# A change to a kernel

A Trainium2 kernel in raw Bass. Each change is traced through the code before it is run; then its result is given, and at the end why.

## The inputs

From the reference program:

~~~python
D_MODEL = 1024
BATCH = 1
SEQ = 256
DEPTH = 2
N_A_LAYERS = DEPTH // 2
N_B_LAYERS = DEPTH - N_A_LAYERS
D_FF = 4 * D_MODEL
NORM_EPS = 1e-6
CHUNK = 128
SGU_WIDTH = D_MODEL
SGU_GROUPS = 8
SGU_GROUP_DIM = SGU_WIDTH // SGU_GROUPS
N_HEADS = 16
N_KV_HEADS = 4
HEADS_PER_GROUP = N_HEADS // N_KV_HEADS
HEAD_DIM = D_MODEL // N_HEADS
CMP_BLOCK = 32
CMP_STRIDE = 16
CMP_HIDDEN = 4 * HEAD_DIM
SEL_BLOCK = 64
N_SELECT = 16
WINDOW = 512
Q_BLOCK = 16
N_BRANCH = 3
FORCE_SCORE = 1e4
DEPTH_2 = 1
GRID_W = 64
CTX_LEN = 256
D_MIX = D_MODEL
GLA_WIDTH = D_MIX // 2
GLA_HEADS = 4
GLA_DV = GLA_WIDTH // GLA_HEADS
GLA_DK = GLA_DV // 2
GLA_QK = GLA_HEADS * GLA_DK
GLA_LOWRANK = 16
GLA_TAU = 16.0
GLA_CHUNK = 64
SC_WIDTH = D_MIX - GLA_WIDTH
D_FF_2 = 2816
EPS = 1e-6
COL_K = 0
COL_V = COL_K + GLA_QK
COL_AF = COL_V + GLA_WIDTH
COL_AB = COL_AF + GLA_LOWRANK
COL_Q = COL_AB + GLA_LOWRANK
COL_OG = COL_Q + GLA_QK
COL_SB = COL_OG + GLA_WIDTH
COL_SC = COL_SB + SC_WIDTH
def setup_inputs(seed=0):
    out = dict(first_inputs(seed))
    for name, value in second_inputs(seed + 1).items():
        if name != "x":
            out[name + "_2"] = value
    return out
def setup_inputs(seed=0):
    import zlib
    import numpy as np
    out = dict(_drawn_inputs(seed))
    spreads = {}
    factors = {'a_ln_b': 3.484,
     'cmp_b1': 5.343,
     'cmp_b2': 3.077,
     'ctx_2': 3.372,
     'b_ada_2': 4.681,
     'g_post_mix_2': 3.356,
     'g_post_ffn_2': 3.361,
     'b_af_2': 5.338,
     'b_ab_2': 5.387,
     'g_head_2': 8.0,
     'b_sc_2': 32.502,
     'b_cf_2': 8.0}
    for name, (base, spread) in spreads.items():
        noise = np.random.default_rng([zlib.crc32(name.encode()), seed]).standard_normal(out[name].shape)
        drawn = base * np.exp(spread * noise) if base else spread * noise
        out[name] = jnp.asarray(drawn.astype(out[name].dtype))
    for name, factor in factors.items():
        out[name] = (out[name] * factor).astype(out[name].dtype)
    return out
~~~

## The kernel

This version passes the check below. Parts that the changes do not touch are left out, as marked.

~~~python
import concourse.bass as bass
from concourse import mybir
F32 = mybir.dt.float32
F32R = mybir.dt.float32r
BF16 = mybir.dt.bfloat16
I8 = mybir.dt.int8
ALU = mybir.AluOpType
ACT = mybir.ActivationFunctionType
AX = mybir.AxisListType
P = 128
T = 256
D = 1024
KT = D // P
# ... lines 14 to 30 left out
        self.bank = []
# ... lines 32 to 34 left out
    def m(self, src, mids=1, width=CH):
        self.nm.append(len(self.src))
        self.um.append(len(self.bank))
        self.mids(mids)
        self.kind.append("M")
        self.order.append(len(self.nm) - 1)
        self.width.append(width)
        self.parts.append(1)
        self.src.append(src)
        return len(self.nm) - 1
# ... lines 45 to 56 left out
    def last_use(self, bank, before=None):
        n = len(self.bank) if before is None else before
        return max([v + 1 for v in range(n) if self.bank[v] == bank], default=0)
def cols(w, c0, n=256):
    return w.rearrange("(k p) n -> p k n", p=P)[:, :, c0:c0 + n]
def rows(w, r0, n=2):
    return w.rearrange("(k p) n -> p k n", p=P)[:, r0:r0 + n, :]
def build(nc, I, out, upto="ffn2"):
# ... lines 65 to 67 left out
    pl = Plan()
    ada_w = {0: I["ada_w"][0], 1: I["ada_w"][1], 2: I["w_ada_2"][0], "kv": I["kv_ada_w"]}
    BATCH = [(0, 0), (0, 0), (0, 2048), (0, 3072), (1, 0), (0, 5120), ("kv", 0), (1, 2048), (2, 0), (1, 3072), (2, 0), (1, 5120),
# ... lines 71 to 90 left out
    def ada_load():
        a = len(pl.na)
        b = max(v for v in range(15) if FIRST[v] <= a)
        w, c0 = BATCH[b]
        i = a - FIRST[b]
        w = ada_w[w].rearrange("(k p) n -> p k n", p=P)
        if b in (S0X, S0):
            c0 = 512 * (b == S0)
            pl.a([w[:, 2 * i:2 * i + 2, 1024 * s + c0:1024 * s + c0 + 512] for s in range(2)], b)
        elif b in GATES:
            pl.a(w[:, 2 * i:2 * i + 2, c0:c0 + 1024], b)
        else:
            i = row_tile(b, i)
            pl.a(w[:, i:i + 1, c0:c0 + 2048], b)
# ... lines 105 to 108 left out
    if has("gmlp"):
        M_V, M_U, M_AO = [], [], []
        for j in range(12):
# ... lines 112 to 118 left out
            elif j < 8:
                M_U.append(pl.m(cols(I["a_w_in"][0], 256 * (j - 4))))
# ... lines 121 to 123 left out
    M_FF = {}
    FF_ADA = {0: [2, 2, 1, 2, 1, 2, 1, 2, 1, 2, 1, 2, 1, 2, 2, 0], 1: [2, 1, 1, 1, 1, 1, 1, 1, 1, 1, 1, 1, 1, 1, 1, 0]}
    FF_ENDS = {0: {4: S1, 7: G0B, 12: SKV, 14: G1A}, 1: {2: G1B, 6: G2A, 14: S2B}}
    def ends_at(f, c):
        return FF_ENDS[f].get(c)
    def ffn_loads(f):
# ... lines 130 to 141 stand in the diff
        pl.restart()
        kv_cols = lambda j: cols(I["kv_w"], 256 * j)
        M_KC = pl.m(kv_cols(0))
        ada_loads(4)
        M_VC, M_KS = [pl.m(kv_cols(j)) for j in (1, 2)]
        late = []
        q_cols = [(cols(I["b_w_in"][0], 256 * c), 1, CH) for c in range(4)]
        for n, (src, mids, width) in enumerate([(kv_cols(j), 1, CH) for j in (4, 3, 5)] + q_cols[0:1] +
                                               [(rows(I["cmp_w1"][j], 8 * c, 8), 0, CH) for j in range(2) for c in range(2)] +
                                               q_cols[1:2] + [(cols(I["b_w_in"][0], 1024, 48), 1, 384)] + q_cols[2:4]):
# ... lines 152 to 156 left out
        M_Q, M_CW, M_GT = [late[3], late[8], *late[10:12]], [late[4:6], late[6:8]], late[9]
# ... lines 158 to 161 left out
    if has("gla"):
        pl.restart()
        w2 = I["w_in_2"][0]
        M_K2 = pl.m(cols(w2, 0), 2)
        pl.bank[-1] = ADA_BANK
        M_AL = pl.m(cols(w2, 768, 128), 2, 1024)
# ... lines 168 to 171 left out
        M_Q2 = pl.m(cols(w2, 800))
        M_SC = [pl.m(cols(w2, 2080 + 256 * j)) for j in range(2)]
        M_SX = [pl.m(cols(w2, 2592 + 256 * j)) for j in range(2)]
        M_SB = [pl.m(cols(w2, 1568 + 256 * j)) for j in range(2)]
        M_OG = [pl.m(cols(w2, 1056 + 256 * j)) for j in range(2)]
# ... lines 177 to 180 left out
    if has("ffn2"):
# ... lines 182 to 185 left out
        M_UP[0], M_GA[0] = pl.m(cols(wup, 0), 0), pl.m(cols(wup, FF2), 0)
        for c in range(CF):
            if c + 1 < CF:
                M_UP[c + 1] = pl.m(cols(wup, 256 * (c + 1)), 0)
                M_GA[c + 1] = pl.m(cols(wup, FF2 + 256 * (c + 1)), 0)
# ... lines 191 to 200 left out
    def sb(name, shape, dt=F32, off=None):
        size = 1
        for s in shape[1:]:
            size *= s
        size *= {F32: 4, F32R: 4, BF16: 2, I8: 1}[dt]
        return nc.alloc_sbuf_tensor_at(name, shape, dt, offset=take(size) if off is None else off)
# ... lines 207 to 211 left out
    hcat = sb("hcat", [P, KT, 2, T], F32R)
    hh, hl = hcat[:, :, 0, :], hcat[:, :, 1, :]
    oK = take(16384)
    gcat = sb("gcat", [P, KT, 2, T], F32R, oK)
    gh, gl = gcat[:, :, 0, :], gcat[:, :, 1, :]
    oS = take(24576)
    yg = sb("yg", [P, 2, D], F32, oS)
    diag2 = sb("diag2", [P, 2, KT, P], F32R, oS)
    diag2_att = sb("diag2_att", [P, 2, KT, P], F32R, oK + 8192)
    t32 = sb("t32", [P, KT, T], F32, oS + 8192)
    h32 = sb("h32", [P, KT, T], F32, oS + 16384)
    gain = sb("gain", [P, D], F32, oS + 16384)
# ... lines 224 to 236 left out
    coef = sb("coef", [P, 14, KT])
    coef2 = sb("coef2", [P, 2, KT], F32R)
    csil = sb("csil", [P, 24])
    cpad = sb("cpad", [P, 2, KT, 32])
# ... lines 241 to 275 left out
    lr = r("lr", [P, 4, 2])
    rK = region(oK, oK + 16384)
    v_tm = rK("v_tm", [P, 2, D])
    u_fm = rK("u_fm", [P, KT, T])
    vrow = sb("vrow", [P, 6, P], F32, oS + 16384)
# ... lines 281 to 286 stand in the diff
    r = region(oP, LIMIT - 8192)
    kc = r("kc", [P, NG, NCP + T])
    kw = r("kw", [P, NG, T])
    HD1 = HD + 1
    v_s = r("v_s", [P, 2, NG, HD1])
# ... lines 292 to 311 left out
    qT = sb("qT", [P, KT, T], F32, oK)
    pp = [sb("pp_even", [P, 2, 768], F32, oK + 8192), sb("pp_odd", [P, 2, 768], F32, oS + 16384)]
    bsh = [sb(f"bsh{j}", [P, NG, T], F32, oS + 8192 + 4096 * j) for j in range(2)]
    pts = sb("pts", [P, 2, 1024], F32, oS + 8192)
    rS = region(oS, oS + 8192)
# ... lines 317 to 320 left out
    rS = region(oS + 16384, oS + 24576)
# ... lines 322 to 325 left out
    bw = [sb(f"bw{j}", [P, 2 * 16 * WIN + P - WIN], F32R, (oS, oK + 8192)[j]) for j in range(2)]
# ... lines 327 to 342 left out
    ctx_tm = sb("ctx_tm", [P, 2, D], F32, oS)
# ... lines 344 to 354 left out
    rS = region(oS, oS + 24576)
# ... lines 356 to 363 left out
    o2 = sb("o2", [P, 4, T], F32, oS + 16384)
    o4 = sb("o4", [P, 4, T], F32, oS + 20480)
# ... lines 366 to 372 left out
    banks = nc.alloc_psum_tensor("bank", [P, 8 * 512], F32)
    ps = [banks[:, 512 * i:512 * i + 512] for i in range(8)]
    def four(buf, slot):
        return buf[:, slot, 0:1024].rearrange("p (k a c) -> p k a c", a=4, c=32)
    def four_times(buf, slot):
        return four(buf, slot)[:, :, 0:1, :].broadcast_to([P, KT, 4, 32])
    sems = {}
    def sem(name):
        if name not in sems:
            sems[name] = nc.alloc_semaphore(name)
        return sems[name]
    raw_full = [sem(f"raw_full{i}") for i in range(RAW)]
    s_hi, s_lo, s_mm = sem("hi_ready"), sem("lo_ready"), sem("chunk_multiplied")
    s_ada, s_mac, s_sum = sem("ada_multiplied"), sem("ada_added"), sem("ada_partitions_summed")
    s_row, s_col, s_read, s_mod = sem("ada_rows_copied"), sem("ada_columns_ready"), sem("ada_columns_read"), sem("mod_ready")
    s_mid = sem("mid_evacuated")
# ... lines 389 to 396 left out
    BIAS = [C_ADAB + {0: 0, 1: 48, "kv": 96, 2: 112}[w] + c0 // P for w, c0 in BATCH]
# ... lines 398 to 408 left out
    s_yb, s_sqy, s_yg, s_x = sem("y_bank_complete"), sem("y_squares"), sem("y_times_gain"), sem("x_ready")
    s_sqx, s_xd, s_xT = sem("x_squares"), sem("norm_diagonal"), sem("x_normed_and_transposed")
    s_t, s_hh, s_h = sem("modulated"), sem("h_hi_ready"), sem("h_ready")
    s_diag, s_gmm, s_gain = sem("gain_diagonal"), sem("gain_rows_multiplied"), sem("gain_rows_ready")
    s_v, s_root = sem("half_of_the_squares"), sem("roots_ready")
# ... lines 414 to 419 stand in the diff
    s_bsh = [sem("k_cmp_shifted"), sem("v_cmp_shifted")]
    s_kcp, s_asm, s_aw = sem("keys_doubled"), sem("attention_masks_ready"), sem("cmp_weights_loaded")
    s_blk, s_hid, s_w2, s_kv = sem("cmp_blocks_split"), sem("cmp_hidden"), sem("cmp_second"), sem("keys_values_ready")
    s_gtT, s_gexp = sem("gates_turned"), sem("gates_exponentials")
    s_S, s_Sev, s_cx, s_nb, s_exp = (sem("scores"), sem("scores_evacuated"), sem("cmp_scores_shifted"), sem("max_ready"),
# ... lines 425 to 441 left out
    s_cm, s_cvh, s_cv, s_msr = sem("conv_multiplied"), sem("conv_high_ready"), sem("conv_split"), sem("gla_mean_squares_read")
    s_l4, s_r4 = sem("gla_mean_squares_logged"), sem("gla_rsqrt_guess")
    s_o4, s_o2, s_ms4, s_gs = sem("gla_heads_done"), sem("gla_squares"), sem("gla_mean_squares"), sem("gla_out_split")
    s_ue, s_tap, s_sil, s_fa, s_chi, s_cact = (sem("conv_input_ready"), sem("taps_added"), sem("conv_silu"),
                                               sem("conv_gated"), sem("conv_hi"), sem("conv_act_ready"))
# ... lines 447 to 453 stand in the diff
    def part(qt, br):
        return slice(PART[qt, br], PART[qt, br] + P * (qt + 1))
    def score_psum(hp, qt, br):
        c0 = [P * qt, (NCP + P) * qt + NCP][br == 0]
        return ps[2 * hp + br][:, c0:c0 + P * (qt + 1)]
    cmp_psum = banks[:, 0:2048].rearrange("p (h b) -> p h b", h=2)[:, :, 0:2 * (NCP + P)]\
        .rearrange("p h (t n) -> p h t n", t=2)[:, :, :, 0:NCP]
    def o_psum(qt, h, br):
        c0 = (3 * (h % 2) + br) * HD1
        return ps[6 + qt][:, c0:c0 + HD1]
# ... lines 464 to 480 left out
    def gain_diagonal(u):
        return diag2_att if u == U_ATT else diag2
# ... lines 483 to 485 left out
    with block:
# ... lines 487 to 529 left out
        def _(act):
# ... lines 531 to 562 left out
            def hi(m):
                full(act, pl.nm[m])
                if m >= SPL:
                    act.wait_ge(s_mm, m - SPL + 1)
                w = pl.width[m]
                if has("gla") and m == M_AL:
                    act.activation(four(whi, m % SPL), four_times(raw, pl.nm[m] % RAW), ACT.Copy).then_inc(s_hi, 1)
                    return
                act.activation(whi[:, m % SPL, 0:w], raw[:, pl.nm[m] % RAW, 0:w], ACT.Copy).then_inc(s_hi, 1)
# ... lines 572 to 575 left out
            def ada_row(b):
# ... lines 577 to 579 left out
                act.activation(stage[:, :], ps[ADA_BANK][:, :], ACT.Copy).then_inc(s_row, 1)
            def gain_row(u, half):
                act.wait_ge(s_gmm, 2 * u + half + 1)
                if u:
                    act.wait_ge(s_x, 4 * u)
                act.activation(gain[:, 512 * half:512 * half + 512], ps[GAIN_BANKS[u][half]][:, :], ACT.Copy).then_inc(s_gain, 1)
# ... lines 586 to 593 left out
            def y_squares(u, m, tt):
                for i in (2 * tt, 2 * tt + 1):
                    if i < 3:
                        act.wait_ge(s_yb, 3 * u + i + 1)
                    else:
                        act.wait_ge(s_mm, m + 1)
                    act.activation(junk[i], ps[i][:, :], ACT.Square, accum_out=ssy[:, tt, i % 2:i % 2 + 1]).then_inc(s_sqy, 1)
                act.wait_ge(s_sqy, 4 * u + 2 * tt + 2)
                root_of(ssy, tt)
            def x_squares(u, tt):
                for i in (2 * tt, 2 * tt + 1):
# ... lines 605 to 608 left out
                    act.activation(junk[i], x[:, tt, 512 * (i % 2):512 * (i % 2) + 512], ACT.Square,
# ... lines 610 to 620 left out
            def ctx_squares():
                act.wait_ge(s_ctx, 16)
                for i in range(4):
                    act.activation(junk[i], ctx_tm[:, i // 2, 512 * (i % 2):512 * (i % 2) + 512], ACT.Square,
                                   accum_out=ssc[:, i // 2, i % 2:i % 2 + 1]).then_inc(s_sqc, 1)
            def modulate(o, c, shift, transposed, banks=X_BANKS, kts=range(KT)):
# ... lines 627 to 646 left out
            if has("gmlp"):
                for j in range(2):
                    m = M_V[2 + j]
                    act.wait_ge(s_mm, m + 1)
                    for tt in range(2):
                        act.activation(v_tm[:, tt, 512 * j:512 * j + 512], ps[V_BANKS[j][tt]][:, :], ACT.Gelu_apprx_tanh).then_inc(s_mid, 1)
                    splits(m + 4)
                for j in range(4):
# ... lines 655 to 657 left out
                    act.wait_ge(s_mm, m + 1)
                    act.activation(u_fm[:, 2 * j:2 * j + 2, :], ps[pl.bank[pl.um[m]]][:, :].rearrange("p (k t) -> p k t", t=T),
                                   ACT.Gelu_apprx_tanh).then_inc(s_mid, 1)
                    splits(min(m + 4, M_AO[0] + 1))
                    if j == 0:
                        for b in range(2):
                            act.wait_ge(s_wsT, b + 1)
                            act.activation(wT[:, 4 * b:4 * b + 4, :], ps[b][:, :].rearrange("p (g t) -> p g t", g=4), ACT.Copy)\
# ... lines 666 to 670 left out
                gain_row(U_GMLP, 0)
                gain_row(U_GMLP, 1)
                splits(M_AO[3] + 2)
                end_of_stage(U_GMLP, M_AO[3], S0B)
            def ffn(f, u):
# ... lines 676 to 691 stand in the diff
                        gain_row(u, c - 14)
                    splits(m0 + min(2 * c + 4, 33))
                    if ends_at(f, c - 1) is not None:
                        ada_row(ends_at(f, c - 1))
                    if c == 8 and f == 0 and has("attn"):
# ... lines 697 to 722 left out
                end_of_stage(u, m0 + 31)
            if has("ffn0"):
                modulate(1, A_N2, S0B, (s_xT, 4))
                splits(M_FF[0] + 3)
                ffn(0, U_FF0)
            if has("attn"):
# ... lines 729 to 734 left out
                def evac(m, dst, view):
                    act.wait_ge(s_mm, m + 1)
                    act.activation(dst, view(mid_of(m)), ACT.Copy).then_inc(s_mid, 1)
                two = lambda b: b[:, :].rearrange("p (k t) -> p k t", k=2)
                act.wait_ge(s_h, 32)
                for j, (m, fm_) in enumerate(((M_KC, kc_fm), (M_VC, vc_fm))):
                    evac(m, fm_[:, :, :], two)
                    splits(m + 4)
                    act.wait_ge(s_mid, pl.um[m] + 1)
                    for half in range(2):
                        for par in range(2):
                            act.dma_start(bsh[j][64 * half:64 * half + 64, par:4:2, 0:T - half],
                                          fm_[64 * par:64 * par + 64, :, half:T]).then_inc(s_bsh[j], 16)
                for m, fm_, to in ((M_KS, ks_fm, kc[:, :, NCP:NCP + T]), (M_KW, kw_fm, kw[:, :, :])):
                    evac(m, fm_[:, :, :], two)
                    splits(m + 4)
                    act.wait_ge(s_mid, pl.um[m] + 1)
                    for half in range(2):
                        for par in range(2):
                            act.dma_start(to[64 * half:64 * half + 64, par:4:2, :], fm_[64 * par:64 * par + 64, :, :])\
# ... lines 755 to 762 left out
                for j in range(2):
                    act.wait_ge(s_mm, M_CW[j][1] + 1)
                    act.activation(ht[:, j, :], ps[j][0:WIN, 0:T], ACT.Copy).then_inc(s_ht, 1)
                    splits((M_GT, M_Q[2])[j] + 1)
                evac(M_Q[1], qT[:, 2:4, :], two)
                for j in range(2):
                    act.wait_ge(s_htT, j + 1)
                    for nt in range(2):
                        act.activation(hid[:, j, nt, :], ps[2 + j][:, WIN * nt:WIN * nt + WIN], ACT.Gelu_apprx_tanh,
                                       bias=vec[:, C_B1 + 2 * j + nt:C_B1 + 2 * j + nt + 1]).then_inc(s_hid, 1)
# ... lines 773 to 791 left out
                def copy_head(h):
# ... lines 793 to 796 left out
                    act.activation(pts[:, hp, 0:512], ps[4][:, :], ACT.Copy).then_inc(s_Tev, 1)
# ... lines 798 to 800 left out
                    act.activation(pts[:, hp, 512:512 + n], ps[5][:, 0:n], ACT.Copy).then_inc(s_Tev, 1)
                def high(p):
# ... lines 803 to 805 left out
                    act.activation(hh[:, p, :].rearrange("p (t n) -> p t n", t=2), turned(p), ACT.Copy).then_inc(s_oev, 1)
# ... lines 807 to 834 left out
            if has("gla"):
# ... lines 836 to 838 left out
                def evac2(m, which, dst, func=ACT.Copy, scale=1.0, view=two):
                    if which == 0:
                        act.wait_ge(s_mm, m + 1)
                    act.activation(dst, view(ps[pl.bank[pl.um[m] + which]]), func, scale=scale).then_inc(s_mid, 1)
# ... lines 843 to 848 left out
                for tt in range(2):
                    act.wait_ge(s_vc2, tt + 1)
                    act.activation(vctx[:, tt, :], ps[pl.bank[V2_CTX + tt]][:, :], ACT.Copy).then_inc(s_mid, 1)
# ... lines 852 to 863 left out
                for tt in range(2):
                    if tt:
                        act.wait_ge(s_mm, M_V2[1] + 1)
                    else:
                        act.wait_ge(s_vx2, 1)
                    act.activation(vx[:, tt, :], ps[pl.bank[V2_X + tt]][:, :], ACT.Copy).then_inc(s_mid, 1)
# ... lines 870 to 893 left out
                act.activation(st[:, :, :, :], ps[2][:, :].rearrange("p (a b c) -> p a b c", a=2, b=2), ACT.Copy).then_inc(s_ste, 1)
# ... lines 895 to 922 left out
                act.activation(cvh, sct[:, :, :], ACT.Copy).then_inc(s_cvh, 1)
# ... lines 924 to 940 left out
            if has("ffn2"):
# ... lines 942 to 944 left out
                def conv_epi(c):
                    act.wait_ge(s_mm, M_UP[c] + 1)
# ... lines 947 to 963 left out
                    act.activation(chi[:, c % 2, :], fa[:, :, :].rearrange("p k t -> p (k t)"), ACT.Copy).then_inc(s_chi, 1)
# ... lines 965 to 972 left out
        def _(dve):
# ... lines 974 to 994 left out
            def mac(a):
# ... lines 996 to 1006 left out
                c0 = 8 * condition(b)
# ... lines 1008 to 1033 left out
            def first_half(sums, tt):
                n_v[0] += 1
                dve.tensor_scalar(sv[:, 0, tt:tt + 1], sums[:, tt, 0:1], 0.25 / D, 0.25 * EPS, ALU.mult, ALU.add).then_inc(s_v, 1)
# ... lines 1037 to 1058 left out
            def update_x(u, e=None, between=None, late=None):
# ... lines 1060 to 1072 left out
                def add(i):
                    dve.wait_ge(s_yg, 4 * u + i + 1)
                    tt, n = i // 2, slice(512 * (i % 2), 512 * (i % 2) + 512)
                    dve.scalar_tensor_tensor(out=x[:, tt, n], in0=yg[:, tt, n], scalar=rsy[:, tt:tt + 1], in1=x[:, tt, n],
                                             op0=ALU.mult, op1=ALU.add).then_inc(s_x, 1)
# ... lines 1078 to 1119 left out
            def mods(b):
                dve.wait_ge(s_col, b + 1)
                if b in (S0X, S0):
                    q = slice(4 * (b == S0), 4 * (b == S0) + 4)
                    half = lambda a: a.rearrange("p (g n) -> p g n", n=8)[:, :, q]
                    dve.tensor_tensor(half(mod[:, S0, :]), ada_sums(b), half(vec[:, BIAS[b]:BIAS[b] + 16]), ALU.add).then_inc(s_read, 1)
                    dve.wait_ge(s_read, b + 1)
                    c, g = COEFS[S0]
                    dve.scalar_tensor_tensor(out=coef[:, c, q], in0=half(mod[:, S0, :])[:, 1, :], scalar=1.0,
                                             in1=vec[:, g + q.start:g + q.stop], op0=ALU.add, op1=ALU.mult).then_inc(s_mod, 1)
# ... lines 1130 to 1155 left out
            dve.tensor_tensor(sel2[:, :], marks[:, 0:2, 0], marks[:, 2:4, 0], ALU.add).then_inc(s_sel, 1)
# ... lines 1157 to 1167 left out
            split_h(0, hh, hl, range(4))
            splits(2)
            mods(S0)
            split_h(0, hh, hl, range(4, 8))
# ... lines 1172 to 1177 left out
            if has("gmlp"):
                splits(M_U[2] + 1)
                dve.wait_ge(s_mid, pl.um[M_V[3]] + 2)
# ... lines 1181 to 1185 left out
                link(dve.tensor_scalar(lr[:, 2, :], mv[:, :, 1], EPS, None, ALU.add))
# ... lines 1187 to 1192 left out
                link(dve.scalar_tensor_tensor(out=lr[:, 2, :], in0=lr[:, 3, :], scalar=1.5, in1=lr[:, 1, :], op0=ALU.add, op1=ALU.mult))
                for tt in range(2):
                    link(dve.tensor_scalar(v_tm[:, tt, :], v_tm[:, tt, :], mv[:, tt, 0:1], lr[:, 2, tt:tt + 1], ALU.subtract, ALU.mult))
                for tt in range(2):
                    link(dve.tensor_tensor(v_tm[:, tt, :], v_tm[:, tt, :], lng[:, :], ALU.mult))
                    dve.tensor_tensor(v_tm[:, tt, :], v_tm[:, tt, :], lnb[:, :], ALU.add).then_inc(s_vn, 1)
                mods(G0A)
                gain_diag(U_GMLP, G_N1)
                splits(M_AO[0] + 1)
                dve.wait_ge(s_h, 8)
                dve.wait_ge(s_mid, pl.um[M_U[3]] + 1)
                dve.wait_ge(s_mm, M_U[3] + 1)
                for b in range(4):
                    dve.wait_ge(s_mix, b + 1)
                    bias = bs_b[:, 2 * b:2 * b + 2, :].rearrange("p g (a t) -> p g a t", a=1).broadcast_to([P, 2, 2, P])
                    q = slice(2 * b, 2 * b + 2)
                    link(dve.tensor_tensor(t32[:, q, :].rearrange("p g (a t) -> p g a t", a=2),
                                           ps[4 + b % 3][:, :].rearrange("p (g a t) -> p g a t", g=2, a=2), bias, ALU.add))
                    link(dve.tensor_tensor(h32[:, q, :], t32[:, q, :], u_fm[:, q, :], ALU.mult))
                    link(dve.tensor_copy(hh[:, q, :], h32[:, q, :]))
                    dve.tensor_tensor(hl[:, q, :], h32[:, q, :], hh[:, q, :], ALU.subtract).then_inc(s_oa, 1)
# ... lines 1214 to 1216 left out
                splits(M_AO[3] + 2)
                if not has("ffn0"):
                    update_x(U_GMLP)
            def ffn(f, u, gain_of):
# ... lines 1221 to 1230 stand in the diff
                for c in range(16):
                    epi(c)
                    splits(m0 + min(2 * c + 4, 33))
                    if ends_at(f, c - 2) is not None:
# ... lines 1235 to 1237 left out
                    if c == 5 and f == 1 and has("gla"):
                        dve.wait_ge(s_sqc, 4)
                        link(dve.tensor_scalar(sv[:, 1, :], ssc[:, :, 0], 0.25 / D, 0.25 * EPS, ALU.mult, ALU.add))
                        link(dve.scalar_tensor_tensor(out=sv[:, 1, :], in0=ssc[:, :, 1], scalar=0.25 / D, in1=sv[:, 1, :],
                                                      op0=ALU.mult, op1=ALU.add))
                        n_v[0] += 1
                        dve.tensor_copy(sv[:, 0, :], sv[:, 1, :]).then_inc(s_v, 1)
                    if c == 7 and f == 1 and has("gla"):
                        dve.wait_ge(s_root, n_v[0])
                        link(dve.tensor_tensor(sv[:, 2, :], root[:, :], root[:, :], ALU.mult))
                        link(dve.tensor_tensor(sv[:, 2, :], sv[:, 2, :], sv[:, 1, :], ALU.add))
# ... lines 1249 to 1264 left out
            if has("ffn0"):
                update_x(U_GMLP, 1, late=S0B)
                split_h(1, hh, hl)
                splits(M_FF[0] + 3)
                ffn(0, U_FF0, G_N3)
            if has("attn"):
                update_x(U_FF0, 2, G1A)
                split_h(2, gh, gl)
                splits(M_KC + 3)
                split_h(3, hh, hl)
                splits(M_VW + 1)
                mods(S2X)
                def compress(j):
                    dve.wait_ge(s_bsh[j], 64)
                    if j:
                        dve.wait_ge(s_mm, M_VW + 1)
                    high, low = (bw[j][:, 16 * WIN * i:16 * WIN * i + 16 * WIN].rearrange("p (i w) -> p i w", w=WIN) for i in range(2))
                    for half in range(2):
                        src = bsh[j][:, :, 16 * half:16 * half + 240].rearrange("p g (c i two) -> p i g c two", c=NC, two=2)[:, :, :, :, 0]
                        pos = vec[:, C_POS + 16 * j + 8 * half:C_POS + 16 * j + 8 * half + 8]
                        pos = pos.rearrange("p (i a b) -> p i a b", a=1, b=1).broadcast_to([P, 8, NG, NC])
                        link(dve.tensor_tensor(blk[:, 8 * half:8 * half + 8, :, :], src, pos, ALU.add))
# ... lines 1287 to 1298 left out
                dve.tensor_scalar(kc[:, :, 0:NC], ps[0][:, 0:60].rearrange("p (g c) -> p g c", g=NG), b2k[:, 0:1], None, ALU.add)\
                   .then_inc(s_kv, 1)
                bias = b2v[0:64, :].rearrange("p (a n) -> p a n", a=1).broadcast_to([64, NG, HD])
                dve.tensor_tensor(vcs[0:64, :, 0:HD], ps[1][0:64, 0:256].rearrange("p (g n) -> p g n", g=NG), bias, ALU.add)\
# ... lines 1303 to 1340 left out
                def branches(p):
# ... lines 1342 to 1347 left out
                    dve.tensor_tensor(flat(o_tm[:, p % 2, :, :, :]), flat(osum), om4[:, :, 2, :], ALU.add).then_inc(s_osum, 1)
                def low(p):
                    dve.wait_ge(s_oev, p + 1)
                    r_ = lambda a: a[:, p, :].rearrange("p (t n) -> p t n", t=2)
                    dve.tensor_tensor(r_(hl), turned(p), r_(hh), ALU.subtract).then_inc(s_oh, 1)
# ... lines 1353 to 1382 left out
            if has("gla"):
# ... lines 1384 to 1386 left out
                for n, a in enumerate((alx, alc)):
                    dve.wait_ge(s_mid, pl.um[M_AL] + n + 1)
# ... lines 1389 to 1428 left out
                def conv(step):
# ... lines 1430 to 1436 left out
                    else:
                        dve.wait_ge(s_mid, pl.um[M_SB[1]] + 1)
                        dve.tensor_tensor(sct[:, :, :], sct[:, :, :], sbt[:, :, :], ALU.mult).then_inc(s_cm, 1)
                splits(M_SX[0] + 1)
                dve.wait_ge(s_mid, pl.um[M_Q2] + 1)
# ... lines 1442 to 1485 left out
                dve.tensor_tensor(hl[:, 0:4, :], o4[:, :, :], hh[:, 0:4, :], ALU.subtract).then_inc(s_gs, 1)
                gain_diag(U_GLA, G_N10)
                splits(M_WO[3] + 2)
            if has("ffn2"):
# ... lines 1490 to 1495 left out
                def conv_epi(c):
# ... lines 1497 to 1514 left out
                    dve.wait_ge(s_mm, M_GA[c] + 1)
# ... lines 1516 to 1534 left out
        def _(pe):
# ... lines 1536 to 1571 left out
            def gain_row(u, half):
                pe.wait_ge(s_diag, 2 * u + half + 1)
# ... lines 1574 to 1582 left out
            def x_transposes(e, tt, kts=range(KT)):
                pe.wait_ge(s_xd, 2 * e + tt + 1)
                for kt in kts:
                    c0 = T * (kt % 2) + P * tt
# ... lines 1587 to 1598 left out
            def ctx_transposes(b):
# ... lines 1600 to 1604 left out
                for kt in (2 * b, 2 * b + 1):
                    for tt in range(2):
                        c0 = T * (kt % 2) + P * tt
                        mm = pe.transpose(ps[ADA_BANK][:, c0:c0 + P], ctx_tm[:, tt, kt * P:kt * P + P], ident[:, :])
                mm.then_inc(s_cT, 1)
            def w_of(m, kts=KT):
                w = pl.width[m] // kts
                v = slice(0, pl.width[m])
                return (whi[:, m % SPL, v].rearrange("p (k n) -> p k n", n=w),
                        wlo[:, m % SPL, v].rearrange("p (k n) -> p k n", n=w))
            def feature_major(m, bank, ah, al, between=None):
                wh, wl = w_of(m)
# ... lines 1617 to 1626 left out
            def token_major(m, bank, ah, al, between=None):
                wh, wl = w_of(m)
# ... lines 1629 to 1639 left out
            def first_product(m, bank, ah, al, o, tm=False):
                wh, wl = w_of(m)
                for kt in range(KT):
                    pe.wait_ge(s_hh, 8 * o + kt + 1)
                    for i in range(2):
                        dst, s = bank[:, T * i:T * i + T], slice(P * i, P * i + P)
                        a, b, c = (ah[:, kt, s], wh[:, kt, :], wl[:, kt, :]) if tm else (wh[:, kt, s], ah[:, kt, :], None)
                        pe.matmul(dst, a, b, start=kt == 0 and i == 0, stop=False, skip_group_check=True)
                        if tm:
                            pe.matmul(dst, a, c, start=False, stop=False, skip_group_check=True)
                        else:
                            pe.matmul(dst, wl[:, kt, s], b, start=False, stop=False, skip_group_check=True)
                    pe.wait_ge(s_h, 8 * o + kt + 1)
                    for i in range(2):
                        dst, s = bank[:, T * i:T * i + T], slice(P * i, P * i + P)
                        a, b = (al[:, kt, s], wh[:, kt, :]) if tm else (wh[:, kt, s], al[:, kt, :])
                        mm = pe.matmul(dst, a, b, start=False, stop=False, skip_group_check=True)
                return mm
            def split_ready(m):
                pe.wait_ge(s_lo, m + 1)
            def mid_free(u):
                if pl.last_use(pl.bank[u], u):
                    pe.wait_ge(s_mid, pl.last_use(pl.bank[u], u))
            def linear_mid(m, ah, al, tm=False, o=None, between=None):
                u = pl.um[m]
                split_ready(m)
                mid_free(u)
                bank = ps[pl.bank[u]]
                if o is not None:
                    mm = first_product(m, bank, ah, al, o, tm)
                elif tm:
                    mm = token_major(m, bank, ah, al)
                else:
                    mm = feature_major(m, bank, ah, al, between)
                mm.then_inc(s_mm, 1)
            def tile_onto_y(m, ah, al, t, first=False):
                wh, wl = w_of(m, 2)
                s, n = slice(P * t, P * t + P), [slice(0, 512), slice(512, 1024)]
                for k in range(2):
                    a, b = ah(k, s), al(k, s)
                    for i, (st_, w) in enumerate(((a, wh), (a, wl), (b, wh))):
                        for half in range(2):
                            mm = pe.matmul(ps[2 * t + half][:, :], st_, w[:, k, n[half]], start=first and k + i == 0, stop=False,
                                           skip_group_check=True)
                return mm
            def last_tile_onto_y(m, ah, al, t):
                wh, wl = w_of(m, 2)
                s = slice(P * t, P * t + P)
                for half in range(2):
                    n = slice(512 * half, 512 * half + 512)
                    for k in range(2):
                        for st_, w in ((ah(k, s), wh), (ah(k, s), wl), (al(k, s), wh)):
                            mm = pe.matmul(ps[2 * t + half][:, :], st_, w[:, k, n], start=False, stop=False, skip_group_check=True)
                    if t + half < 2:
                        mm.then_inc(s_yb, 1)
                return mm
            def rows_onto_y(m, ah, al, first=False):
                split_ready(m)
                for t in range(2):
                    mm = tile_onto_y(m, ah, al, t, first)
                mm.then_inc(s_mm, 1)
            def last_rows_onto_y(m, ah, al):
                split_ready(m)
                for t in range(2):
                    mm = last_tile_onto_y(m, ah, al, t)
                mm.then_inc(s_mm, 1)
            def end_of_y(m, r0, r1, between, then):
                split_ready(m)
                tile_onto_y(m, *r0, 0)
                between()
                split_ready(m + 1)
                last_tile_onto_y(m + 1, *r1, 0)
                then()
                tile_onto_y(m, *r0, 1).then_inc(s_mm, 1)
                last_tile_onto_y(m + 1, *r1, 1).then_inc(s_mm, 1)
            def h_rows(k0):
                return (lambda k, s: hh[:, k0 + k, s]), (lambda k, s: hl[:, k0 + k, s])
            def ffn(f, o, u, meanwhile=dummies, first=lambda: None):
# ... lines 1718 to 1724 stand in the diff
                    return at_(fhi), at_(flo)
                boundary(2 * f + 1, meanwhile, first)
                ff_in(0, o=o)
                if f == 1:
                    ada_cols(S2)
                for c in range(15):
                    if c == 14:
                        pe.wait_ge(s_gain, 2 * u + 1)
                    ff_in(c + 1)
                    if ends_at(f, c - 1) is not None:
                        ada_sum(ends_at(f, c - 1))
# ... lines 1736 to 1742 stand in the diff
                        ada_chunks(FF_ADA[f][c])
                        if ends_at(f, c - 1) is not None:
                            ada_cols(ends_at(f, c - 1))
                def squares_ready():
                    pe.wait_ge(s_fact, c0 + 16)
# ... lines 1748 to 1752 left out
                end_of_y(m0 + 30, r14, (at_(fhi), at_(flo)), squares_ready, lambda: ada_cols(ends_at(f, 14)))
# ... lines 1754 to 1778 left out
            def v_tile(j, tt, ready=None, between=None):
                m, r = M_V[j], j // 2
                wh, wl = w_of(m, 4)
                dst, t = ps[V_BANKS[j % 2][tt]][:, :], slice(tt * P, tt * P + P)
                for k in range(4):
# ... lines 1784 to 1788 left out
                    pe.matmul(dst, hh[:, kt, t], wh[:, k, :], start=kt == 0, stop=False, skip_group_check=True)
                    if ready:
                        pe.wait_ge(s_h, kt + 1)
                    pe.matmul(dst, hl[:, kt, t], wh[:, k, :], start=False, stop=False, skip_group_check=True)
                if ready:
                    split_ready(m)
                for k in range(4):
                    kt = 4 * r + k
                    mm = pe.matmul(dst, hh[:, kt, t], wl[:, k, :], start=False, stop=kt == KT - 1, skip_group_check=True)
                if tt:
                    mm.then_inc(s_mm, 1)
            if has("gmlp"):
                pe.wait_ge(s_vec, 2)
                for j in range(4):
# ... lines 1803 to 1806 left out
                    else:
                        split_ready(M_V[j])
# ... lines 1809 to 1833 left out
                def mix(b):
                    for g in (2 * b, 2 * b + 1):
                        for tt in range(2):
                            c0 = (g % 2) * T + tt * P
# ... lines 1838 to 1842 left out
                pe.wait_ge(s_mid, pl.um[M_U[3]] + 1)
# ... lines 1844 to 1859 left out
            if has("attn"):
# ... lines 1861 to 1871 left out
                for j in range(2):
                    pe.wait_ge(s_blk, j + 1)
                    for c in range(2):
                        m = M_CW[j][c]
                        split_ready(m)
                        wh, wl = w_of(m)
# ... lines 1878 to 1883 left out
                        mm.then_inc(s_mm, 1)
# ... lines 1885 to 1893 left out
                wh, wl = w_of(M_GT)
# ... lines 1895 to 1899 left out
                mm.then_inc(s_mm, 1)
# ... lines 1901 to 1911 left out
                pe.wait_ge(s_mid, pl.um[M_GT] + 1)
# ... lines 1913 to 1917 left out
                def scores(p):
                    if p:
                        pe.wait_ge(s_Sev, 2 * p)
                    if p % 2 == 0:
                        pe.wait_ge(s_mid, pl.um[M_Q[p // 2]] + 1)
# ... lines 1923 to 1937 left out
                def turn(h):
# ... lines 1939 to 1942 left out
                    else:
                        pe.wait_ge(s_gexp, 1)
                        pe.wait_ge(s_mid, pl.um[M_Q[2]] + 1)
# ... lines 1946 to 1950 left out
                    for br in range(2):
                        for qt in range(2):
                            at_ = part(qt, br).start
                            for kt in range(qt + 1):
                                c0 = kt * T + (qt - kt) * P
# ... lines 1956 to 1976 left out
                for p in range(NPAIR):
# ... lines 1978 to 1987 left out
                    if p == 0:
                        pe.wait_ge(s_mid, pl.um[M_Q[3]] + 1)
# ... lines 1990 to 1992 left out
                tile_onto_y(M_BO[0], *h_rows(0), 1, True).then_inc(s_mm, 1)
# ... lines 1994 to 2010 left out
            if has("gla"):
# ... lines 2012 to 2017 left out
                first_product(M_K2, ps[pl.bank[pl.um[M_K2] + 1]], hh, hl, 6).then_inc(s_mm, 1)
                def linear_two(m, tm):
# ... lines 2020 to 2028 left out
                    mm.then_inc(s_mm, 1)
                def values_of(u, ah, al_, token_tile):
                    for j in range(2):
                        split_ready(M_V2[j])
                        wh, wl = w_of(M_V2[j], 4)
# ... lines 2034 to 2048 left out
                def own_tile(mm, j, tt):
                    if tt:
                        mm.then_inc(s_mm, 1)
# ... lines 2052 to 2055 left out
                pe.wait_ge(s_mid, pl.um[M_AL] + 2)
# ... lines 2057 to 2103 left out
                for m, levels in ((M_SC[0], (0, 1)), (M_SC[1], (2, 3)), (M_SX[0], (4,)), (M_SX[1], (5,)), (M_SB[0], (6,)),
                                  (M_SB[1], (7, 8)), (M_OG[0], ())):
                    linear_mid(m, hh, hl)
                    if m == M_SC[0]:
                        pe.wait_ge(s_mid, pl.um[M_Q2] + 1)
# ... lines 2109 to 2113 left out
                pe.wait_ge(s_mid, pl.um[M_OG[0]] + 1)
# ... lines 2115 to 2127 left out
                pe.wait_ge(s_mid, pl.um[M_OG[1]] + 1)
# ... lines 2129 to 2139 left out
            if has("ffn2"):
# ... lines 2141 to 2145 left out
                def up(m, bank, o=None):
                    split_ready(m)
                    if o is None:
                        feature_major(m, ps[bank], hh, hl).then_inc(s_mm, 1)
                    else:
                        first_product(m, ps[bank], hh, hl, o).then_inc(s_mm, 1)
# ... lines 2152 to 2178 left out
        def _(pool):
# ... lines 2180 to 2199 left out
            if has("attn"):
                pool.wait_ge(s_mm, M_FF[0] + 32)
# ... lines 2202 to 2210 left out
            if has("gla"):
                pool.wait_ge(s_mm, M_FF[1] + 1)
# ... lines 2213 to 2229 left out
                pool.wait_ge(s_mm, M_FF[1] + 32)
# ... lines 2231 to 2251 left out
                pool.wait_ge(s_mid, pl.um[M_SX[1]] + 1)
# ... lines 2253 to 2279 left out
~~~

## The check

Each version is built for the chip and then run in the instruction-level simulator with its race detector on. The run must end, and the outputs must be finite and agree with the reference within bounds. A version can fail by a data race, a semaphore race, a deadlock, NaN or inf, wrong values, a read of memory that it has not written, or a refusal by the build. The simulator fills memory that was never written with NaN and refuses most reads of bytes that still belong to an earlier tile.

## Change 1, to the kernel above

~~~diff
--- before.py
+++ after.py
@@ -130,12 +130,12 @@
         pl.restart()
         win, wout = I["ff_w_in"][f], I["ff_w_out"][f]
         M_FF[f] = pl.m(cols(win, 0))
-        pl.m(cols(win, 256))
+        pl.m(cols(win, 256), 2)
         for c in range(16):
             pl.m(rows(wout, 2 * c), 0)
             ada_loads(FF_ADA[f][c])
             if c < 14:
-                pl.m(cols(win, 256 * (c + 2)))
+                pl.m(cols(win, 256 * (c + 2)), 2)
     if has("ffn0"):
         ffn_loads(0)
     if has("attn"):
@@ -281,6 +281,8 @@
     r = region(oP, LIMIT)
     fr = r("fr", [P, 512])
     fm = r("fm", [P, 512])
+    rl = sb("rl", [P, 512], F32, oS + 20480)
+    cb = sb("cb", [P, 2, T], F32, oS + 22528)
     fhi = r("fhi", [P, 3, 512], F32R)
     flo = r("flo", [P, 3, 512], F32R)
     NC, NCP, HD, NG, NH = 15, 16, 64, 4, 16
@@ -414,6 +416,7 @@
     s_lv, s_lr, s_vn = sem("v_variance_ready"), sem("v_rsqrt_guess"), sem("v_normed")
     s_wsT, s_wTc, s_wT = sem("ws_transposed"), sem("ws_copied"), sem("ws_masked")
     s_mix, s_oa = sem("mixed"), sem("gmlp_out_split")
+    s_fu, s_rl, s_cb = sem("ffn_first_features_multiplied"), sem("ffn_relu_ready"), sem("ffn_low_halves_copied")
     s_fsq, s_fh, s_fact = sem("ffn_squared"), sem("ffn_hi"), sem("ffn_act_ready")
     s_out = sem("out_stored")
     s_ht, s_htT = sem("cmp_hidden_rows"), sem("cmp_hidden_transposed")
@@ -447,7 +450,7 @@
     d_ch, a_ch, g_ch = sem("vector_chain"), sem("scalar_chain"), sem("gpsimd_chain")
     U_GMLP, U_FF0, U_ATT, U_FF1, U_GLA, U_FF2 = range(6)
     N_UPD = [0, 1, 2, 3, 4, 5, 6][stage_n]
-    GAIN_BANKS = {U_GMLP: (5, 6), U_FF0: (6, 4), U_ATT: (6, 6), U_FF1: (6, 4), U_GLA: (4, 5), U_FF2: (7, 5)}
+    GAIN_BANKS = {U_GMLP: (5, 6), U_FF0: (5, 4), U_ATT: (6, 6), U_FF1: (5, 4), U_GLA: (4, 5), U_FF2: (7, 5)}
     CTX_STEPS = (9, 10, 11, 12)
     NPAIR = NH // 2
     PART = {(0, 0): 0, (0, 1): P, (1, 0): 2 * P, (1, 1): 4 * P}
@@ -676,16 +679,19 @@
                 m0, c0 = M_FF[f], 16 * f
                 u0 = pl.um[m0]
                 def epi(c):
-                    m = m0 + (2 * c - 1 if c else 0)
-                    act.wait_ge(s_mm, m + 1)
-                    if c0 + c > 0:
-                        act.wait_ge(s_fh, c0 + c)
-                        act.wait_ge(s_fsq, c0 + c)
-                    act.activation(fr[:, :], ps[pl.bank[u0 + c]][:, :], ACT.Relu).then_inc(s_mid, 1)
-                    act.wait_ge(s_mid, u0 + c + 1)
+                    for k in range(2 if c else 0):
+                        if k:
+                            act.wait_ge(s_mm, m0 + 2 * c)
+                        else:
+                            act.wait_ge(s_fu, 15 * f + c)
+                        act.wait_ge(s_mid, u0 + max(2 * c - 2 + k, 1))
+                        act.activation(cb[:, k, :], ps[pl.bank[u0 + 2 * c - 1 + k]][:, T:2 * T], ACT.Copy).then_inc(s_cb, 1)
+                    act.wait_ge(s_mid, u0 + 2 * c + 1)
+                    act.activation(rl[:, :], fr[:, :], ACT.Relu).then_inc(s_rl, 1)
+                    act.wait_ge(s_rl, c0 + c + 1)
                     if c0 + c > 0:
                         act.wait_ge(s_fact, c0 + c)
-                    act.activation(fm[:, :], fr[:, :], ACT.Square).then_inc(s_fsq, 1)
+                    act.activation(fm[:, :], rl[:, :], ACT.Square).then_inc(s_fsq, 1)
                 for c in range(16):
                     epi(c)
                     if c >= 14:
@@ -1221,10 +1227,19 @@
                 m0, c0 = M_FF[f], 16 * f
                 mid0 = pl.um[m0]
                 def epi(c):
-                    dve.wait_ge(s_mid, mid0 + c + 1)
+                    if c0 + c > 0:
+                        dve.wait_ge(s_rl, c0 + c)
+                    if c == 0:
+                        dve.wait_ge(s_mm, m0 + 1)
+                        dve.tensor_copy(fr[:, :], ps[pl.bank[mid0]][:, :]).then_inc(s_mid, 1)
+                    for k in range(2 if c else 0):
+                        dve.wait_ge(s_cb, 30 * f + 2 * c - 1 + k)
+                        dve.tensor_tensor(fr[:, T * k:T * k + T], ps[pl.bank[mid0 + 2 * c - 1 + k]][:, 0:T], cb[:, k, :], ALU.add).then_inc(s_mid, 1)
+                    dve.wait_ge(s_mid, mid0 + 2 * c + 1)
                     if c >= 3:
                         dve.wait_ge(s_mm, m0 + 2 * (c - 3) + 3)
-                    dve.tensor_tensor(fhi[:, c % 3, :], fr[:, :], fr[:, :], ALU.mult).then_inc(s_fh, 1)
+                    dve.scalar_tensor_tensor(out=fhi[:, c % 3, :], in0=fr[:, :], scalar=0.0, in1=fr[:, :],
+                                             op0=ALU.max, op1=ALU.mult).then_inc(s_fh, 1)
                     dve.wait_ge(s_fh, c0 + c + 1)
                     dve.wait_ge(s_fsq, c0 + c + 1)
                     dve.tensor_tensor(flo[:, c % 3, :], fm[:, :], fhi[:, c % 3, :], ALU.subtract).then_inc(s_fact, 1)
@@ -1718,7 +1733,20 @@
                 m0, c0 = M_FF[f], 16 * f
                 u0 = pl.um[m0]
                 def ff_in(c, o=None):
-                    linear_mid(m0 + (2 * c - 1 if c else 0), hh, hl, o=o)
+                    if c == 0:
+                        linear_mid(m0, hh, hl, o=o)
+                        return
+                    m = m0 + 2 * c - 1
+                    split_ready(m)
+                    wh, wl = w_of(m)
+                    for nt in range(2):
+                        mid_free(u0 + 2 * c - 1 + nt)
+                        bank, n = ps[pl.bank[u0 + 2 * c - 1 + nt]], slice(P * nt, P * nt + P)
+                        for kt in range(KT):
+                            pe.matmul(bank[:, :], wh[:, kt, n], hcat[:, kt, :, :].rearrange("p s t -> p (s t)"),
+                                      start=kt == 0, stop=False, skip_group_check=True)
+                            mm = pe.matmul(bank[:, 0:T], wl[:, kt, n], hh[:, kt, :], start=False, stop=kt == KT - 1, skip_group_check=True)
+                        mm.then_inc(s_mm if nt else s_fu, 1)
                 def squares(c):
                     pe.wait_ge(s_fact, c0 + c + 1)
                     at_ = lambda b: (lambda k, s: b[:, c % 3, T * k + s.start:T * k + s.stop])
@@ -1736,7 +1764,7 @@
                     if c + 1 in CTX_STEPS and f == 1 and has("gla"):
                         ctx_transposes(CTX_STEPS.index(c + 1))
                     if c >= 13:
-                        pe.wait_ge(s_mid, u0 + c)
+                        pe.wait_ge(s_mid, u0 + 2 * c + 1)
                         gain_row(u, c - 13)
                     if c < 14:
                         rows_onto_y(m0 + 2 * c + 2, *squares(c), first=c == 0)
~~~

### Trace

1. The diff, in order.
 - Load plan: each `cols(win, ...)` chunk after the first takes 2 mids instead of 1, so a feed-forward stage has 1 + 30 = 31 mids (16 before).
 - SBUF: new `rl` (2048 B at oS+20480) and `cb` (2048 B at oS+22528).
 - Semaphores: new `s_fu`, `s_rl`, `s_cb`.
 - `GAIN_BANKS` for U_FF0 and U_FF1: (6, 4) becomes (5, 4).
 - ScalarE `epi`: copies the low halves to `cb`, relus `fr` into `rl`, squares `rl` into `fm`. It no longer evacuates PSUM with `s_mid`.
 - VectorE `epi`: copies mid 0, adds PSUM and `cb` into `fr` with `s_mid`, and forms `fhi` as max(fr,0)*fr.
 - TensorE `ff_in`: one bank per 128 features, 512 moving columns of `hcat`.
 - TensorE gain rows wait for `u0 + 2 * c + 1` instead of `u0 + c`.

2. Do plan and signals agree? `um` is the first mid of a load. Chunk c ≥ 1 owns mids 2c-1 and 2c, and `ff_in` and both `epi` index them as `2 * c - 1 + k`. VectorE increments `s_mid` once at c=0 and twice per later chunk: 31, the number planned. `M_K2` already takes two mids with the same `um + which` form.

3. Which banks do mids take? The body of `mids` is left out. The earlier code fits a rotation 6, 4, 5: its gain half 0 in bank 6 needed mid 12 gone, and half 1 in bank 4 needed mid 13 gone. Under that rotation mid 26 is in bank 5, 27 in 6, 28 in 4, 29 in 5, 30 in 6. At c=13 the wait is u0+27, so mids 0..26 are read and bank 5 is free for half 0, while 27 and 28 sit in 6 and 4. At c=14 the wait `s_gain, 2 * u + 1` precedes `ff_in(15)`, whose mid 29 reuses bank 5. Then u0+29 frees mid 28's bank 4 for half 1. The new pair (5, 4) matches this exactly.

4. Is the product right? `wh` times the 512 columns gives high·hh in 0:256 and high·hl in 256:512. `wl` times `hh` adds to 0:256. The first matmul has `start` and covers the whole bank, so every later `start=False` write accumulates within the same group. Output is 512 fp32, exactly one bank. `hcat` is [P, KT, 2, T], so s and t merge contiguously. The low half plus the high half gives the same three terms as `first_product`. `fr[:, T*k:...]` follows the layout that `at_` reads.

5. Can `hl` be incomplete at `ff_in(1)`? `ff_in(0, o=o)` goes through `first_product`, which waits `s_h` up to 8*o+8 on the same queue. That also orders the boundary's modulated buffers before the new bank 4 and 5 writes.

6. Completion signals: `nt=0` increments `s_fu`, `nt=1` increments `s_mm`. By the Trainium skill's TensorE page, matmuls complete in program order, so `s_mm` covers both halves and weight slots are released only after the last read. Chunk 1 of f=0 gives `s_fu` 1, chunk 15 gives 15, and f=1 chunk 1 gives 16: the wait `15 * f + c`. `s_cb` at c=1 is 1 and 2, at c=15 is 29 and 30, and at f=1 starts at 31: matched by `30 * f + 2 * c - 1 + k`.

7. PSUM overlap: ScalarE reads columns T:2T of a bank and VectorE reads 0:T of it. The Trainium skill's PSUM page says even two reads collide on one bank and quadrant. VectorE waits for that very copy's `s_cb` first, while ScalarE's k=1 copy is in the next bank. TensorE reuses the bank through `mid_free`, on the VectorE increment that follows both reads. One tensor input is PSUM and the other SBUF, which is legal.

8. Reuse of `cb`: chunk c, k=0 overwrites data read for mid 2c-3. The wait is count 2c-2, exactly that read's increment. k=1 waits 2c-1, the read of mid 2c-2. At c=1 the clamp gives 1, with nothing older to protect within the stage. Between stages the much higher `u0` covers it.

9. Reuse of `fr`, `rl`, `fm`: VectorE rewrites `fr` after `s_rl` of the previous chunk, and its own previous read ended at its `s_fh` wait. Is `rl` overwritten while the earlier Square reads it, with no direct wait on ScalarE? Relu(c) needs `u0 + 2 * c + 1`, which VectorE raises only after its previous `epi` waited for `s_fsq`, so the order exists transitively. Square waits `s_rl` and, for `fm`, `s_fact`. Relu and the fused VectorE product both wait for the `s_mid` of the adds before reading `fr`.

10. `s_mid` now has two producers, ScalarE outside and VectorE inside these stages. Can increments mix? VectorE's first one follows `s_mm, m0 + 1`. TensorE reached that after the earlier evacuations, with visible waits such as `pl.um[M_U[3]] + 1` and `pl.um[M_Q[3]] + 1`. At the end TensorE's last squares wait for `s_fact`, after the last add, before any `M_KC` product. The producers hand over in order.

11. Could the tighter bank use hang? `ff_in(c+1)` nt=1 takes mid 2c+2 and needs mid 2c-1, the first add of `epi(c)`. That needs `ff_in(c)`, already done, plus `splits(m0 + 2c + 2)` on both engines. The largest index there is m0+2c+1, needing `s_mm` m0+2c+2-SPL. TensorE has already finished `rows_onto_y` for c-1, so `s_mm` is m0+2c+1. For c=14, ScalarE's gain row needs only the row issued at c=13. No cycle.

12. Space aliasing: `gain` is 4096 B from oS+16384 and ends where `rl` begins. `cb` ends at oS+24576, the end of that area. `h32` kt 4..7 shares these bytes. Its use in the gMLP output split precedes `s_oa`, hence the first Relu. `pp_odd` is finished before the second stage. `ctx_tm` occupies oS to oS+8192 only. During f=1 the context chunks are also transposed at steps 9..12. Whether their modulation goes to `t32` or to `h32` is in omitted lines. The same holds for the GpSimd writes, so no conflict can be asserted.

13. Numeric form: max(fr,0)*fr equals relu squared, rounded to F32R. `fm` is the unrounded square, and `flo` the difference. Nothing new can produce NaN, and `cb` is fully written before each add.

14. Weighing: the printed counts, banks and waits agree, and no certain fault was found. The riskiest new access is the two-engine read of a bank with reuse two chunks later, closed by `dve.wait_ge(s_cb, 30 * f + 2 * c - 1 + k)` and `mid_free`. The residual risk is an unseen writer of the upper `h32` bytes during the second feed-forward, which would be a race. The forecast is a pass.

Verdict before the run: it passes the check (chance of passing: 76 in 100).

### Result

The version passed the check. It also gave the right result on a Trainium2 chip.

## Why change 1 passed

A near version failed with a data race:

~~~text
PsumBankConflict: PSUM bank conflict (core 0): PE WRITE(bank) and the earlier DVE READ(bank) both use PSUM bank 6, partitions 0-31, and nothing orders them: the earlier instruction is DVE instruction #145 and engine PE is only synchronized with DVE instructions through #144.
Prior Instruction I-2676 : DVE TensorCopy wait:S[chunk_multiplied]>=13 out=[dt.float32@fr_97_set+256:[[512, 128], [1, 256]]] in=[dt.float32@bank_set+3328:[[4096, 128], [1, 256]]]  update:S[mid_evacuated]++1
[cut]
~~~

From that version to this one (the hunks that bear on the fault; 3 others are left out):

~~~diff
--- before.py
+++ after.py
@@ -130,5 +130,5 @@
         pl.restart()
         win, wout = I["ff_w_in"][f], I["ff_w_out"][f]
-        M_FF[f] = pl.m(cols(win, 0), 2)
+        M_FF[f] = pl.m(cols(win, 0))
         pl.m(cols(win, 256), 2)
         for c in range(16):
@@ -1228,16 +1228,13 @@
                 mid0 = pl.um[m0]
                 def epi(c):
-                    m = m0 + (2 * c - 1 if c else 0)
                     if c0 + c > 0:
                         dve.wait_ge(s_rl, c0 + c)
-                    for k in range(2):
-                        half = fr[:, T * k:T * k + T]
-                        if c == 0:
-                            dve.wait_ge(s_mm, m + 1)
-                            dve.tensor_copy(half, ps[pl.bank[mid0]][:, T * k:T * k + T]).then_inc(s_mid, 1)
-                        else:
-                            dve.wait_ge(s_cb, 30 * f + 2 * c - 1 + k)
-                            dve.tensor_tensor(half, ps[pl.bank[mid0 + 2 * c + k]][:, 0:T], cb[:, k, :], ALU.add).then_inc(s_mid, 1)
-                    dve.wait_ge(s_mid, mid0 + 2 * c + 2)
+                    if c == 0:
+                        dve.wait_ge(s_mm, m0 + 1)
+                        dve.tensor_copy(fr[:, :], ps[pl.bank[mid0]][:, :]).then_inc(s_mid, 1)
+                    for k in range(2 if c else 0):
+                        dve.wait_ge(s_cb, 30 * f + 2 * c - 1 + k)
+                        dve.tensor_tensor(fr[:, T * k:T * k + T], ps[pl.bank[mid0 + 2 * c - 1 + k]][:, 0:T], cb[:, k, :], ALU.add).then_inc(s_mid, 1)
+                    dve.wait_ge(s_mid, mid0 + 2 * c + 1)
                     if c >= 3:
                         dve.wait_ge(s_mm, m0 + 2 * (c - 3) + 3)
@@ -1744,6 +1741,6 @@
                     wh, wl = w_of(m)
                     for nt in range(2):
-                        mid_free(u0 + 2 * c + nt)
-                        bank, n = ps[pl.bank[u0 + 2 * c + nt]], slice(P * nt, P * nt + P)
+                        mid_free(u0 + 2 * c - 1 + nt)
+                        bank, n = ps[pl.bank[u0 + 2 * c - 1 + nt]], slice(P * nt, P * nt + P)
                         for kt in range(KT):
                             pe.matmul(bank[:, :], wh[:, kt, n], hcat[:, kt, :, :].rearrange("p s t -> p (s t)"),
~~~

The code's rule is that `last_use` returns v + 1, so `mid_free` waits until the `s_mid` increment of the bank's last mid. That is sound only if each mid has one increment, fired when its bank's reads are done.

Chunk 0 could most easily have broken this, as it fills a single bank. Here it has one mid, and `dve.tensor_copy(fr[:, :], ps[pl.bank[mid0]][:, :]).then_inc(s_mid, 1)` reads all 512 columns with one increment. The next user of bank 6, likely mid u0+3, waits u0+1, which covers the whole read. Later chunks put one half in each bank, and each add follows the low-half copy through `s_cb`.

The near version gave chunk 0 two mids, but both copies read `ps[pl.bank[mid0]]`. The message's read starts at element 3328 = 6·512 + 256: bank 6, second half, the k=1 copy, whose increment makes u0+2. `mid_free` for the next user of bank 6 asked only for u0+1, hence "only synchronized with DVE instructions through #144". The message as printed does not name the writing matmul; by the rotation it is likely `ff_in(1)` with nt=1, mid u0+3. The Trainium skill's PSUM page makes TensorE writing a bank × quadrant while VectorE reads it an error on the chip; no chip run of that version is shown.

The trace in hindsight. The forecast was right. Step 2 decided it, by counting one `s_mid` increment per mid (31), together with step 7's "through `mid_free`, on the VectorE increment that follows both reads". The count alone does not settle it: the near version also matched, with two increments for the two mids of chunk 0. Step 2 did count c=0 apart, but neither step checked that chunk 0's increment follows the whole read of its bank, which is where the near version broke.

Step 14 is false in "reuse two chunks later": mid 2c-1 shares its bank with mid 2c+2, which chunk c+1 fills, one chunk later; only mid 2c waits for chunk c+2. Step 11 had the right numbers.

Step 3 inferred the rotation because `mids` is left out; the message agrees that mid 0 is in bank 6. Step 12 left the upper `h32` bytes open on left-out lines; the pass shows no race or wrong value there in the simulator.

To carry over. When a change alters how many PSUM slots a load reserves or how many instructions read them, check that each slot's counted increment fires only after the last read of that slot's own bank, or that the bank's next writer also waits for that read, above all in the chunk handled differently from the rest.
